# A change to a kernel

A Trainium2 kernel in raw Bass. Each change is traced through the code before it is run; then its result is given, and at the end why.

## The inputs

From the reference program:

~~~python
D_MODEL = 1024
BATCH = 1
SEQ = 256
DEPTH = 2
PLE_DIM = 256
N_MIXERS = 2
D_FF = 2816
FFN_HALF = 0.5
MLA_HEADS = 16
MLA_Q_RANK = 512
MLA_KV_RANK = 256
MLA_NOPE = 64
MLA_ROPE = 32
MLA_V = 64
ROPE_THETA = 10000.0
FOX_HEADS = 16
FOX_HEAD_DIM = 64
Q_BLOCK = 128
EPS = 1e-6
N_MLA_LAYERS = (DEPTH + N_MIXERS - 1) // N_MIXERS
N_FOX_LAYERS = DEPTH // N_MIXERS
DEPTH_2 = 1
BRANCH_W = D_MODEL // 2
POOL_WINDOWS = (2, 4, 8, 16)
N_POOL_GROUPS = len(POOL_WINDOWS)
POOL_GROUP_W = BRANCH_W // N_POOL_GROUPS
DILATED_GROUPS = ((128, 1), (512, 4), (2048, 16))
N_ATT_GROUPS = len(DILATED_GROUPS)
HEAD_DIM = 64
HEADS_PER_GROUP = BRANCH_W // HEAD_DIM
N_ATT_HEADS = N_ATT_GROUPS * HEADS_PER_GROUP
QKV_W = N_ATT_HEADS * HEAD_DIM
NUM_BUCKETS = 32
MAX_DISTANCE = 1024
IN_W = 2 * BRANCH_W + 3 * QKV_W + BRANCH_W + 2 * D_MODEL
RMS_EPS = 1e-6
NEG_INF = -1e30
_drawn_inputs = setup_inputs
def setup_inputs(seed=0):
    out = dict(first_inputs(seed))
    for name, value in second_inputs(seed + 1).items():
        if name != "x":
            out[name + "_2"] = value
    return out
def setup_inputs(seed=0):
    import zlib
    import numpy as np
    out = dict(_drawn_inputs(seed))
    spreads = {}
    factors = {'mla_g_q_lat': 3.292,
     'mla_g_qn': 3.404,
     'mla_g_kn': 3.43,
     'fox_g_qn': 3.068,
     'fox_g_kn': 2.706,
     'norm_gain_2': 3.971,
     'b_gate_2': 28.701,
     'rel_bias_2': 4.641,
     'pool_scale_2': 3.137}
    for name, (base, spread) in spreads.items():
        noise = np.random.default_rng([zlib.crc32(name.encode()), seed]).standard_normal(out[name].shape)
        drawn = base * np.exp(spread * noise) if base else spread * noise
        out[name] = __import__('jax').numpy.asarray(drawn.astype(out[name].dtype))
    for name, factor in factors.items():
        out[name] = (out[name] * factor).astype(out[name].dtype)
    return out
~~~

## The kernel

This version passes the check below. Parts that the changes do not touch are left out, as marked.

~~~python
from contextlib import ExitStack
import numpy as np
import concourse.bass as bass
from concourse import mybir
F32 = mybir.dt.float32
F32R = mybir.dt.float32r
BF16 = mybir.dt.bfloat16
I32 = mybir.dt.int32
ALU = mybir.AluOpType
ACT = mybir.ActivationFunctionType
AX = mybir.AxisListType.X
P = 128
# ... lines 13 to 19 left out
H = 16
QR, KVR, ROPE, NOPE = 512, 256, 32, 64
DQ = NOPE + ROPE
# ... lines 23 to 27 left out
RING = 4
GC = 2048
# ... lines 30 to 49 left out
def plan():
    sizes = {
# ... lines 52 to 55 left out
        "mla": (14, 12 + H, (H // 2 + 2, H // 2 + 2, H + 2, H + 1), (H + 2, H + 2, H + 2, H + 1)),
# ... lines 57 to 61 left out
    order = [("n0", "norm"), ("f0", "ffn_t"), ("n1", "norm"), ("mla", "mla"), ("n2", "norm"),
             ("f1", "ffn_p"), ("n3", "norm"), ("p0", "ple"), ("n4", "norm"), ("f2", "ffn"), ("n5", "norm"),
             ("fox", "fox"), ("n6", "norm"), ("f3", "ffn_p"), ("n7", "norm"), ("p1", "ple"), ("n8", "norm"),
             ("b2", "b2")]
    g = q = 0
    f, r = [0] * 4, [0] * 4
    at = {}
    for name, kind in order:
        at[name] = (g, q, tuple(f), tuple(r))
        dg, dq, df, dr = sizes[kind]
        g, q = g + dg, q + dq
        f = [a + b for a, b in zip(f, df)]
# ... lines 74 to 79 stand in the diff
HEADS = heads_at()
TABLE_AT = (2, 4, 6)
S_FILL = 10
OT_READS = tuple(HEADS["mla"][1][b] + H for b in range(4))
OT_FILLS = tuple(HEADS["mla"][0][b] + (H // 2, H // 2, H, H)[b] for b in range(4))
SHARE_FILLS = (2, 2, 1, 1)
B2_END = tuple(HEADS["b2"][1][b] + U_FILLS[b] + SHARE_FILLS[b] for b in range(4))
PAIRS = H // 2
MLA_KV, MLA_Q = (4, 7), (5, 6, 8, 9)
# ... lines 89 to 98 left out
def build(nc, I, out):
    with ExitStack() as ctx:
        def sem(name):
            return ctx.enter_context(nc.semaphore(name))
# ... lines 103 to 109 left out
        raw = sb("raw", [P, RING, GC])
        wh = sb("wh", [P, RING, GC], F32R)
        wl = sb("wl", [P, RING, GC], F32R)
# ... lines 113 to 141 left out
        fl = sb("fl", [P, 3, NT, H])
# ... lines 143 to 259 left out
        raw_in = [sem(f"raw_in{i}") for i in range(RING)]
# ... lines 261 to 264 left out
        hi_done = sem("hi_done")
        lo_done = sem("lo_done")
# ... lines 267 to 274 left out
        rstd_done = sem("rstd_done")
        xh_done = sem("xh_done")
        silu_done = sem("silu_done")
        ah_done = sem("ah_done")
        gate_done = sem("gate_done")
        lat_sq = sem("lat_sq")
        lat_rstd = sem("lat_rstd")
        lh_done = sem("lh_done")
        kv_ready = sem("kv_ready")
        h_half = sem("h_half")
# ... lines 285 to 290 stand in the diff
        heads_ss = sem("heads_ss")
        heads_rstd = sem("heads_rstd")
        heads_ready = sem("heads_ready")
        q_rotated = sem("q_rotated")
        max_done = sem("max_done")
        exp_done = sem("exp_done")
        rin_done = sem("rin_done")
        forget_exp = sem("forget_exp")
        forget_in = sem("forget_in")
        decay_out = sem("decay_out")
# ... lines 301 to 331 left out
        def columns(g):
            gm, gx = PLAN["mla"][0], PLAN["fox"][0]
# ... lines 334 to 337 left out
            return DK * H if g == gx + 2 else GC
# ... lines 339 to 341 left out
        def copy_kv(eng, fill, t, n):
# ... lines 343 to 345 left out
            for dst, part in ((dk, src[:, :, 0:NOPE]), (dv, src[:, :, NOPE:])):
                if eng is nc.scalar:
                    c = nc.scalar.activation(dst, part, ACT.Copy, scale=lrs[:, 1, t:t + 1])
# ... lines 349 to 352 left out
        def _(sp):
            def room(g, i=0):
                if g >= RING + 2:
                    sp.wait_ge(lo_done, g - RING - 1 + RING * i)
                elif g >= RING:
                    sp.wait_ge(piece_lo, 4 * (g - RING + 1))
            def fetch(g, parts, i=0):
                room(g, i)
                for dst, src in parts:
                    sp.dma_start(dst, src).then_inc(raw_in[g % RING], 16)
            def tall(g, w, row, col, n=512):
                dst = raw[:, g % RING, 0:4 * n].rearrange("p (k n) -> p k n", k=4)
                src = w[row:row + 512, col:col + n].rearrange("(k p) n -> p k n", p=P)
                fetch(g, [(dst[:, 2 * j:2 * j + 2, :], src[:, 2 * j:2 * j + 2, :]) for j in range(2)])
            def wide(g, w, row, col=0):
                dst = raw[:, g % RING, :].rearrange("p (k n) -> p k n", k=2)
                src = w[row:row + 256, col:col + D].rearrange("(k p) n -> p k n", p=P)
                fetch(g, [(dst[:, j:j + 1, :], src[:, j:j + 1, :]) for j in range(2)])
            def gate_up(g, w, k, c, i=0):
                dst = raw[:, g % RING, :].rearrange("p (k u n) -> p k u n", k=4, u=2)
                fetch(g, [(dst[:, :, j, :], w[512 * k:512 * k + 512, bass.ds(c * 256 + j * FF, 256)]
                           .rearrange("(k p) n -> p k n", p=P)) for j in range(2)], i)
            def ffn(name, w_in, w_out):
                g0 = PLAN[name][0]
                peel = 3 if g0 == 0 else 1
                for c in range(peel):
                    for k in range(2):
# ... lines 380 to 382 left out
                        for j in range(4 * k, 4 * k + 4):
                            sp.dma_start(raw[:, k, 512 * (j % 4):512 * (j % 4) + 512].rearrange("p (u n) -> p u n", u=2),
# ... lines 385 to 398 left out
            g = PLAN["mla"][0]
# ... lines 400 to 418 left out
            for n, c in enumerate(FOX_CHUNKS):
                for k in range(2):
                    tall(g + fox_group(n) + k, I["fox_w_in"][0], 512 * k, 512 * c)
                if n == 0:
                    dst = raw[:, (g + 2) % RING, 0:DK * H].rearrange("p (k n) -> p k n", k=DK)
# ... lines 424 to 442 left out
        def rows_ready(eng, r, t):
            if r == 0:
                eng.wait_ge(x_in[t], 16)
            elif r in (4, 8):
                eng.wait_ge(h_added, NT * (r // 4 - 1) + t + 1)
            else:
                q = {1: PLAN["f0"][1] + 12, 2: PLAN["mla"][1] + 11 + H, 3: PLAN["f1"][1] + 12,
# ... lines 450 to 469 left out
        OH = {"mla": 0, "fox": 4, "b2": 4 + PAIRS}
        @block.tensor
        def _(pe):
# ... lines 473 to 476 left out
            def wait_group(g, i=0):
                pe.wait_ge(lo_done, g - 1 + RING * i)
# ... lines 479 to 491 left out
            def tall_group(g, q, ah_, al_, k0, kts, n, first, last, x_wait=None):
                s = g % RING
                for k in range(kts):
# ... lines 495 to 497 left out
                    for t in range(NT):
                        mm = products(acc(q, t)[:, 0:n], ah_[:, k0 + k, t * P:(t + 1) * P],
                                      al_[:, k0 + k, t * P:(t + 1) * P],
                                      wh[:, s, k * n:(k + 1) * n], wl[:, s, k * n:(k + 1) * n],
# ... lines 502 to 661 left out
            def heads(ready):
# ... lines 663 to 701 left out
                def step(i):
# ... lines 703 to 710 left out
                def begin():
# ... lines 712 to 730 left out
            def turn_o(t, k):
                b, o = 2 * t + k % 2, (k // 2) * P
                pe.wait_ge(m_read[3], HEADS["mla"][1][3] + 2 * k + 2)
# ... lines 734 to 740 left out
            def o_high(k, first):
                wait_group(PLAN["mla"][0] + 10 + k // 2)
                pe.wait_ge(oh_done, OH["mla"] + k % 2 + 1)
# ... lines 744 to 816 left out
            begin, step = heads(mla_ready)
# ... lines 818 to 1188 left out
        def _(act):
            act.dma_start(ident[:, :], I["c_mats"][0]).then_inc(ident_in, 16)
            act.dma_start(gains[:, :], I["gains"]).then_inc(gains_in, 16)
            done = [2]
            def raw_at(g):
                return 32 * (g // RING + (g % RING >= 2))
            def piece(k):
                w = slice(512 * (k % 4), 512 * (k % 4) + 512)
                act.wait_ge(piece_in[k], 16)
                act.activation(wh[:, k // 4, w], raw[:, k // 4, w], ACT.Copy).then_inc(piece_hi, 1)
            def split(g, i=0):
                s, n = g % RING, columns(g)
                act.wait_ge(raw_in[s], raw_at(g) + 32 * i)
                if g >= RING:
                    act.wait_ge(w_used, g - RING + 1 + RING * i)
                act.activation(wh[:, s, 0:n], raw[:, s, 0:n], ACT.Copy).then_inc(hi_done, 1)
            def split_half(n):
                g = done[0]
                s, w = g % RING, slice(n * GC // 2, (n + 1) * GC // 2)
                act.wait_ge(raw_in[s], raw_at(g))
                act.wait_ge(w_used, g - RING + 1)
                e = act.activation(wh[:, s, w], raw[:, s, w], ACT.Copy)
                if n:
                    e.then_inc(hi_done, 1)
                    done[0] += 1
            def split_to(n):
                for g in range(done[0], min(n, NGROUPS)):
                    split(g)
                done[0] = max(done[0], min(n, NGROUPS))
            def split_halves():
                g = done[0]
                s = g % RING
                act.wait_ge(raw_in[s], raw_at(g))
                act.wait_ge(w_used, g - RING + 1)
                for n in range(2):
                    w = slice(n * GC // 2, (n + 1) * GC // 2)
                    act.activation(wh[:, s, w], raw[:, s, w], ACT.Copy).then_inc((hi_half, hi_done)[n], 1)
                done[0] += 1
# ... lines 1227 to 1230 left out
            def round_x(name, r, t, k):
# ... lines 1232 to 1238 left out
                act.activation(x_cols(xh, r, k, t), turned(r, k, t), ACT.Copy,
                               scale=gains[:, c:c + 1]).then_inc(xh_done, 1)
            def norm(name, r, before=None, gate=False):
                for t in range(NT):
# ... lines 1243 to 1250 left out
                    if r == 1 and t:
                        split_halves()
                        squares(r, 0)
                        split_to(done[0] + 1)
                        squares(r, 1)
                        continue
                    if r != 1 and t == (0 if r else NT - 1):
                        split_to(done[0] + 1)
# ... lines 1259 to 1263 left out
            def ffn(name, r):
                g0, q0, f0, _ = PLAN[name]
                def silus(c, i=0):
                    q, g = q0 + c, g0 + 2 * c + 1
                    for t in range(NT):
# ... lines 1269 to 1271 left out
                        act.activation(sg[:, c % 2, t, :], acc(q, t)[:, 0:256], ACT.Silu,
                                       scale=rstd[:, t:t + 1]).then_inc(silu_done, 1)
                def round_a(c, i=0):
                    b = c % 2
                    act.wait_ge(m_ready[b], f0[b] + c // 2 + 1 + i)
                    act.activation(ah[:, bass.ds(i * 4 + 2 * c, 2), :],
                                   M[:, b, :].rearrange("p (k n) -> p k n", k=2), ACT.Copy).then_inc(ah_done, 1)
# ... lines 1279 to 1294 left out
                done[0] = g0 + 2 * FCH + 2
                split_to(g0 + 2 * FCH + 3)
                round_a(FCH - 1)
                if name in ("f1", "f3"):
                    act.wait_ge(m_ready[2], f0[2] + 1)
                    act.activation(ph[:, :, :], M[:, 2, :].rearrange("p (k n) -> p k n", k=2), ACT.Copy)\
# ... lines 1301 to 1303 left out
            act.activation(rs[:, 0, 0:1], gains[:, 0:1], ACT.Copy)
# ... lines 1305 to 1309 left out
            g, q, f, r = PLAN["mla"]
            split_to(g + 4)
            for t in range(NT):
                tile_ready(act, q, t, g + 1)
                act.activation(lat[:, t, QR:QR + KVR], acc(q, t)[:, 0:KVR], ACT.Square, scale=scaled(1, t),
                               accum_out=lss[:, 1, t:t + 1]).then_inc(lat_sq, 1)
                act.activation(kpr[:, t, :], acc(q, t)[:, KVR:KVR + ROPE], ACT.Square, scale=rstd[:, t:t + 1],
                               accum_out=kss[:, t:t + 1]).then_inc(lat_sq, 1)
            def round_latents(ks):
                for k in ks:
                    act.wait_ge(m_ready[k // 2], f[k // 2] + 1)
                    c = G_QLAT + k
                    act.activation(lh[:, k, :], M[:, k // 2, (k % 2) * S:(k % 2 + 1) * S], ACT.Copy,
                                   scale=gains[:, c:c + 1]).then_inc(lh_done, 1)
# ... lines 1324 to 1326 left out
            for t in range(NT):
                tile_ready(act, q + 1, t, g + 3)
                act.activation(lat[:, t, 0:QR], acc(q + 1, t), ACT.Square, scale=rstd[:, t:t + 1],
# ... lines 1330 to 1345 left out
            def square_queries(c, t):
                w = slice(768 * c, 768 * c + 768)
                q = PLAN["mla"][1]
# ... lines 1349 to 1353 left out
            def queries(n):
# ... lines 1355 to 1357 left out
                act.activation(qn[:, 0, 384 * n:384 * n + 384], acc(fill, 0)[:, 0:384], ACT.Copy,
                               scale=lrs[:, 0, 0:1]).then_inc(acc_read[fill % 2], 1)
# ... lines 1360 to 1377 left out
            def heads():
                f, _ = HEADS["mla"]
                sq = PLAN["mla"][1] + S_FILL
                def copy_queries(i):
                    tb, tn = i % 2, i // 2
                    act.wait_ge(m_ready[tb], f[tb] + tn + 1)
                    if i >= 2:
                        act.wait_ge(acc_ready, sq + i - 1)
                    act.activation(qkT[0:DQ, i % 2, 0:S], M[0:DQ, tb, 0:S], ACT.Copy,
                                   scale=headg[0:DQ, 0:1]).then_inc(m_read[tb], 1)
                def exponentials(j):
                    act.wait_ge(max_done, j + 1)
                    if j >= 2:
                        act.wait_ge(m_ready[2], f[2] + j - 1)
                    for t, (a, b) in enumerate(((0, P), (P, 3 * P))):
                        act.activation(probs[:, j % 2, a:b], acc(sq + j, 0)[:, a:b], ACT.Exp,
                                       bias=nmx[:, t, j:j + 1], scale=hrs[:, t, j:j + 1],
                                       accum_out=rs[:, t, j:j + 1]).then_inc(acc_read[(sq + j) % 2], 1)
                def step(i):
                    if i < H:
                        copy_queries(i)
                    if 0 <= i - 1 < H:
                        exponentials(i - 1)
                def begin():
                    for i in range(3):
                        copy_queries(i)
                    exponentials(0)
                    copy_queries(3)
                    exponentials(1)
                    copy_queries(4)
                    exponentials(2)
                    square_queries(1, 0)
                    copy_queries(5)
                    exponentials(3)
                    square_queries(1, 1)
# ... lines 1413 to 1431 stand in the diff
            ffn("f1", 2)
            def ple(name, nname, r, after, r_after):
                g, q, _, _ = PLAN[name]
                def sigmoids(t):
                    for n in range(2):
                        tile_ready(act, q + n, t, g + 3)
                        act.activation(gate[:, t, 512 * n:512 * n + 512], acc(q + n, t), ACT.Sigmoid,
                                       scale=scaled(r, t)).then_inc(acc_read[(q + n) % 2], 1)
                norm(nname, r, lambda t: split_to(g + 4), True)
# ... lines 1441 to 1458 left out
            def even(i):
                if i < PAIRS:
                    act.wait_ge(m_ready[0], hf[0] + 2 * i + 1)
                    act.activation(qTf[:, :], M[:, 0, 0:S], ACT.Copy, scale=headg[:, 2:3]).then_inc(m_read[0], 1)
                if 0 <= i - 2 < PAIRS:
                    j = i - 2
                    act.wait_ge(m_ready[3], hf[3] + 2 * j + 2)
                    act.activation(of(j), M[:, 3, 0:S], ACT.Copy).then_inc(m_read[3], 1)
            def odd(i):
                if 0 <= i - 2 < PAIRS:
                    j = i - 2
                    act.wait_ge(m_read[2], hr[2] + 2 * j + 2)
                    act.activation(oh[:, j, :], of(j), ACT.Copy).then_inc(oh_done, 1)
                j = i - 1
                if 0 <= j < PAIRS:
                    act.wait_ge(m_ready[3], hf[3] + 2 * j + 1)
                    act.activation(pTf[:, 1, :], M[:, 3, 0:3 * P], ACT.Copy).then_inc(m_read[3], 1)
                if i < PAIRS:
                    for lane in range(2):
                        act.wait_ge(m_read[lane], hr[lane] + 2 * i + 2)
                        for t, (a, b) in enumerate(((0, P), (P, 3 * P))):
                            part = prf[:, i % 2, lane, a:b]
                            e = act.activation(part, part, ACT.Exp, scale=-1.0, bias=nmx[:, t, 2 * i + lane:2 * i + lane + 1],
# ... lines 1482 to 1487 left out
            for n, c in enumerate(FOX_CHUNKS):
                w, fill = fox_group(n), q + fox_fill(n)
                for k in range(2 if n else 0):
                    split_to(g + w + k + 3)
                    if n == 1 and k == 0:
                        act.wait_ge(m_read[3], r[3] + 1)
                        act.activation(fl[:, 1, :, :], fl[:, 0, :, :], ACT.Abs).then_inc(forget_exp, 1)
                        act.wait_ge(forget_exp, 1)
                        act.activation(fl[:, 1, :, :], fl[:, 1, :, :], ACT.Exp, scale=-1.0).then_inc(forget_exp, 1)
                        act.wait_ge(forget_exp, 2)
                        act.activation(fl[:, 1, :, :], fl[:, 1, :, :], ACT.Ln, bias=1.0).then_inc(forget_exp, 1)
                    for half in range(2):
                        attend((w + k, half))
                for t in range(NT):
# ... lines 1502 to 1504 left out
                    if c < 4:
# ... lines 1506 to 1508 left out
                        act.activation(sqf[:, m % 2, t, :], acc(fill, t), ACT.Square,
                                       scale=scaled(5, t)).then_inc(heads_sq, 1)
                    else:
                        act.activation(vf[:, t, 512 * (c - 4):512 * (c - 3)], acc(fill, t), ACT.Copy,
                                       scale=rstd[:, t:t + 1]).then_inc(acc_read[fill % 2], 1)
                    if n == 0:
                        if t == 0:
                            act.wait_ge(acc_read[q % 2], acc_reads(q - 2))
                        act.activation(qf[:, t, 0:512], acc(q, t), ACT.Copy).then_inc(acc_read[q % 2], 1)
            for n in range(FOX_REST, 2 * PAIRS + 4):
                (odd if n % 2 else even)(n // 2)
                if n in FOX_SPLITS:
                    split_to(g + 16 + FOX_SPLITS.index(n))
# ... lines 1522 to 1527 left out
            def even(i):
                if i < NU:
                    n = 256 if UNITS[i][0] == 0 else 512
                    act.wait_ge(m_ready[0], hf[0] + 2 * i + 1)
                    act.activation(qT2[:, 0:n], M[:, 0, 0:n], ACT.Copy, scale=HD ** -0.5).then_inc(m_read[0], 1)
                if i:
                    act.wait_ge(m_ready[3], hf[3] + i)
                    act.activation(pT2[:, 1, :], M[:, 3, :], ACT.Copy).then_inc(m_read[3], 1)
# ... lines 1536 to 1556 left out
            for c, (what, j) in enumerate(B2_CHUNKS):
                fill = q + B2_FILL[c]
                for k in range(2):
# ... lines 1560 to 1567 left out
                    if w == B2_COMBINE + 1:
                        act.wait_ge(shares, 1)
                        part = cmb[:, 1, :].rearrange("p (t g h) -> p t g h", t=NT, g=G3)
                        for n in range(G3):
                            act.activation(wide[n].rearrange("p t (h d) -> p t h d", d=HD),
                                           part[:, :, n, :].unsqueeze(3).to_broadcast([P, NT, H8, HD]), ACT.Copy)\
                               .then_inc(share_wide, 1)
                    if w == B2_COMBINE + 6:
                        pf = q + B2_YBT
                        for b in range(2):
                            act.wait_ge(acc_read[pf % 2], acc_reads(pf) - 1 + b)
                            act.activation(ybh[:, 2 * b:2 * b + 2, :], yt[:, 2 * b:2 * b + 2, :], ACT.Copy)\
                               .then_inc(oh_done, 1)
                    if k == 1:
                        for t in range(NT):
                            if what in ("q", "v"):
                                tile_ready(act, fill, t, g + w)
                                act.activation(qkv[:, j % 2, 0 if what == "q" else 2, t, :], acc(fill, t),
                                               ACT.Copy, scale=scaledp(t)).then_inc(acc_read[fill % 2], 1)
                            elif what in ("a_gate", "b_gp"):
                                tile_ready(act, fill, t, g + w)
                                act.activation((s_a if what == "a_gate" else s_b)[:, t, :], acc(fill, t),
                                               ACT.Silu, scale=scaledp(t)).then_inc(acc_read[fill % 2], 1)
                            elif what == "g":
# ... lines 1592 to 1596 left out
                if c == 10:
                    pf = q + B2_POOL
                    for t in range(NT):
                        tile_ready(act, pf, t, None)
                        act.activation(plT[:, 2 * t:2 * t + 2, :],
                                       acc(pf, t).rearrange("p (k n) -> p k n", k=2), ACT.Copy)\
                           .then_inc(acc_read[pf % 2], 1)
                if c == 12:
                    pf = q + B2_YAT
                    for k in range(4):
                        act.wait_ge(acc_ready, pf + 1)
                        act.activation(yah[:, k, :], acc(pf, k // 2)[:, (k % 2) * S:(k % 2 + 1) * S], ACT.Copy,
                                       scale=gains[:, G_POOL + k:G_POOL + k + 1]).then_inc(oh_done, 1)
            split_to(g + 39)
            for b in range(4):
# ... lines 1612 to 1615 left out
                act.activation(zh[:, b % 2::2, t * P:(t + 1) * P], M[:, b, :].rearrange("p (k n) -> p k n", k=4),
                               ACT.Copy).then_inc(oh_done, 1)
# ... lines 1618 to 1624 left out
            act.activation(hn[:, 1, 0:512], hn[:, 1, 0:512], ACT.Copy, scale=scaled(9, 1)).then_inc(y_done, 1)
# ... lines 1626 to 1628 left out
        def _(dve):
            done = [2]
# ... lines 1631 to 1633 left out
                ins.then_inc(v_step, 1)
                dve.wait_ge(v_step, steps[0])
            def piece(k):
                w = slice(512 * (k % 4), 512 * (k % 4) + 512)
                dve.wait_ge(piece_hi, k + 1)
                dve.tensor_tensor(wl[:, k // 4, w], raw[:, k // 4, w], wh[:, k // 4, w].bitcast(F32), ALU.subtract)\
                   .then_inc(piece_lo, 1)
            def split(g, i=0):
                s, n = g % RING, columns(g)
# ... lines 1643 to 1656 stand in the diff
                dve.wait_ge(hi_done, g - 1)
                e = dve.tensor_tensor(wl[:, s, w], raw[:, s, w], wh[:, s, w].bitcast(F32), ALU.subtract)
                if n:
                    e.then_inc(lo_done, 1)
                    done[0] += 1
            def split_to(n):
                for g in range(done[0], min(n, NGROUPS)):
                    split(g)
                done[0] = max(done[0], min(n, NGROUPS))
            def split_halves():
                g = done[0]
                s = g % RING
                for n in range(2):
                    w = slice(n * GC // 2, (n + 1) * GC // 2)
                    if n:
                        dve.wait_ge(hi_done, g - 1)
                    dve.tensor_tensor(wl[:, s, w], raw[:, s, w], wh[:, s, w].bitcast(F32), ALU.subtract)\
                       .then_inc((lo_half, lo_done)[n], 1)
                done[0] += 1
            def rest_x(name, r, t, k, n):
                dve.wait_ge(xh_done, NT * DK * r + n + 1)
                c = NORM_GAIN[r] + k
                dve.scalar_tensor_tensor(x_cols(xl, r, k, t), turned(r, k, t), gains[:, c:c + 1],
                                         x_cols(xh, r, k, t).bitcast(F32),
                                         ALU.mult, ALU.subtract).then_inc(m_read[place(r, k, t)[0]], 1)
# ... lines 1682 to 1691 left out
            def angles_reduced():
# ... lines 1693 to 1700 left out
                link(dve.tensor_scalar(turns[:, :, :], turns[:, :, :], big, None, ALU.add))
                link(dve.tensor_scalar(turns[:, :, :], turns[:, :, :], -big, None, ALU.add))
# ... lines 1703 to 1705 left out
                for part in (c1, c2, c3):
                    link(dve.scalar_tensor_tensor(ang[:, :, :], turns[:, :, :], -part, ang[:, :, :],
                                                  ALU.mult, ALU.add))
                link(dve.tensor_scalar(rc[:, 0, :, :], ang[:, :, :], float(np.pi / 2), None, ALU.add))
                link(dve.tensor_scalar(wrap[:, :, :], rc[:, 0, :, :], float(np.pi), -2.0 * float(np.pi),
                                       ALU.is_gt, ALU.mult))
                link(dve.tensor_tensor(rc[:, 0, :, :], rc[:, 0, :, :], wrap[:, :, :], ALU.add))
# ... lines 1713 to 1715 left out
            def head_constants():
# ... lines 1717 to 1720 left out
                for n, scale in enumerate((DQ ** -0.5, 1.0, -HD ** -0.5, 1.0)):
                    rows = HD if n < 2 else P
                    link(dve.tensor_scalar(headg[0:rows, n:n + 1], hraw[0:rows, n:n + 1], scale, None, ALU.mult))
# ... lines 1724 to 1736 left out
            def residual(q, g, scale, t):
                for n in range(2):
                    tile_ready(dve, q + n, t, g)
                    part = h[:, t, 512 * n:512 * n + 512]
                    dve.scalar_tensor_tensor(part, acc(q + n, t), scale, part, ALU.mult, ALU.add)\
                       .then_inc(acc_read[(q + n) % 2], 1)
            def next_norm(name, r, q, g, scale, more=1):
                if name == "n1":
                    at = TURN_AT[name]
                    residual(q, g, scale, 0)
                    for k in range(DK):
                        if k == at:
                            residual(q, g, scale, 1)
# ... lines 1750 to 1754 left out
                for t in range(NT):
                    residual(q, g, scale, t)
                    if t and more == 2:
                        dve.wait_ge(hi_done, done[0] - 1)
                        split_halves()
                        split_to(done[0] + 1)
                    rest(name, r, t)
                if more == 1:
                    split_to(done[0] + more)
            def ffn(name, r, after):
# ... lines 1765 to 1773 left out
                def rest_a(c, i=0):
                    b = c % 2
                    dve.wait_ge(ah_done, base + c + 1 + 2 * i)
                    dve.tensor_tensor(al[:, bass.ds(i * 4 + 2 * c, 2), :], pair(M[:, b, :]),
                                      ah[:, bass.ds(i * 4 + 2 * c, 2), :].bitcast(F32), ALU.subtract)\
# ... lines 1779 to 1794 left out
                done[0] = g0 + 2 * FCH + 2
                split_to(g0 + 2 * FCH + 3)
                rest_a(FCH - 1)
                if name in ("f1", "f3"):
                    dve.wait_ge(ph_done, 1 if name == "f1" else 2)
                    dve.tensor_tensor(pl[:, :, :], pair(M[:, 2, :]), ph[:, :, :].bitcast(F32), ALU.subtract)\
# ... lines 1801 to 1815 left out
            g, q, f, r = PLAN["mla"]
# ... lines 1817 to 1822 left out
            def rest_latents(ks):
                for k in ks:
# ... lines 1825 to 1827 left out
                    e = dve.scalar_tensor_tensor(ll[:, k, :], M[:, k // 2, (k % 2) * S:(k % 2 + 1) * S],
                                                 gains[:, c:c + 1], lh[:, k, :].bitcast(F32),
                                                 ALU.mult, ALU.subtract)
                    if k % 2:
                        e.then_inc(m_read[k // 2], 1)
            def rotate(eng, x1, x2, table, tmp, ln):
                for n, (x, c) in enumerate(((x1, 0), (x2, 1), (x1, 2), (x2, 3))):
                    ln(eng.tensor_tensor(tmp[n], x, table[c], ALU.mult))
                ln(eng.tensor_tensor(x1, tmp[0], tmp[1], ALU.subtract))
                ln(eng.tensor_tensor(x2, tmp[2], tmp[3], ALU.add))
# ... lines 1838 to 1846 left out
            def sum_keys(c, t):
                dve.wait_ge(heads_sq, 2 * NT * c + t + 1)
                o = hss[:, 2 + t, 8 * c:8 * c + 8]
                link(dve.tensor_reduce(o, heads3(sqb[:, t, 1024 * c:1024 * c + 512], NOPE), AX, ALU.add))
                dve.tensor_scalar(o, o, kss[:, t:t + 1], None, ALU.add).then_inc(heads_ss, 1)
            def sum_queries(c, t):
                dve.wait_ge(heads_sq, 2 * NT * c + NT + t + 1)
                dve.tensor_reduce(hss[:, t, 8 * c:8 * c + 8], heads3(sqb[:, t, 768 * c:768 * c + 768], DQ),
                                  AX, ALU.add).then_inc(heads_ss, 1)
# ... lines 1856 to 1899 left out
            def heads():
                f, r = HEADS["mla"]
                sq = PLAN["mla"][1] + S_FILL
# ... lines 1903 to 1933 left out
                def step(i):
# ... lines 1935 to 1942 left out
                def begin():
# ... lines 1944 to 1965 left out
                return begin, step
            def rest_rows(done, banks):
                for b in banks:
                    t = b // 2
                    dve.wait_ge(oh_done, done + b + 1)
                    dve.tensor_tensor(xl[:, b % 2::2, t * P:(t + 1) * P],
                                      M[:, b, :].rearrange("p (k n) -> p k n", k=4),
                                      xh[:, b % 2::2, t * P:(t + 1) * P].bitcast(F32), ALU.subtract)\
                       .then_inc(m_read[b], 1)
            def matrix_out(g, q, r, nname):
# ... lines 1976 to 1979 left out
                split_to(done[0] + 1)
                rest(nname, r, 1)
            begin, step = heads()
            begin()
            for i in range(6, H + 3):
                if i == H + 2:
                    rest_rows(OH["mla"], range(1))
                step(i)
                if i == 6:
# ... lines 1989 to 1998 stand in the diff
            def ple(name, nname, r, after):
                g, q, _, _ = PLAN[name]
                def embed(t, n, between=None):
                    fill = q + 2 + n
                    if t == 0:
                        dve.wait_ge(acc_ready, fill + 1)
                    elif n == 0:
                        dve.wait_ge(proj_ready, 1 if name == "p0" else 2)
                    else:
# ... lines 2008 to 2015 left out
                    e = dve.tensor_tensor(h[:, t, cols], h[:, t, cols], gate[:, t, cols], ALU.add)
                    if n:
                        e.then_inc(h_added, 1)
                    elif name == "p1":
# ... lines 2020 to 2036 left out
                split_to(done[0] + 1)
# ... lines 2038 to 2042 left out
            def sum_heads(m):
                for t in range(NT):
                    dve.wait_ge(heads_sq, 8 + 2 * m + t + 1)
                    dve.tensor_reduce(hss[:, t, 8 * (m % 2):8 * (m % 2) + 8], heads3(sqf[:, m % 2, t, :], HD),
                                      AX, ALU.add).then_inc(heads_ss, 1)
# ... lines 2048 to 2060 left out
            def part_at(n):
                if n - 1 in FOX_SPLITS:
                    split_half(0)
                    if n == FOX_SPLITS[-1] + 1:
                        split_half(1)
                elif n - 2 in FOX_SPLITS[:-1]:
                    split_half(1)
# ... lines 2068 to 2077 left out
            def odd(i):
# ... lines 2079 to 2085 left out
                if i < PAIRS:
# ... lines 2087 to 2090 left out
                    for lane in range(2):
# ... lines 2092 to 2094 left out
                        dve.tensor_tensor_reduce(pv[:, 0:P], M[:, lane, 0:P], decay[:, 1, head, :], 1.0, 3.0e38,
                                                 ALU.add, ALU.min, nmx[:, 0, head:head + 1])
                        dve.tensor_tensor_reduce(pv[:, P:3 * P].rearrange("p (t k) -> p t k", t=NT),
                                                 M[:, lane, P:3 * P].rearrange("p (t k) -> p t k", t=NT),
                                                 decay[:, :, head, :], 1.0, 3.0e38,
                                                 ALU.add, ALU.min, nmx[:, 1, head:head + 1])\
# ... lines 2101 to 2105 left out
                if 0 <= i - 2 < PAIRS:
                    j = i - 2
                    dve.wait_ge(oh_done, OH["fox"] + j + 1)
                    dve.tensor_tensor(ol[:, j, :], of(j), oh[:, j, :].bitcast(F32), ALU.subtract).then_inc(ol_done, 1)
# ... lines 2110 to 2120 left out
            for t in range(NT):
                e = dve.scalar_tensor_tensor(fl[:, 0, t, :], M[:, 3, t * H:(t + 1) * H], scaled(5, t), bf[:, :],
                                             ALU.mult, ALU.add)
            e.then_inc(m_read[3], 1)
            for n in range(1, 6):
                m = n - n // 3
                for k in range(2):
# ... lines 2128 to 2130 left out
                    if w == 3:
                        dve.wait_ge(forget_exp, 3)
                        for t in range(NT):
                            dve.scalar_tensor_tensor(fl[:, 2, t, :], fl[:, 0, t, :], 0.0, fl[:, 1, t, :],
                                                     ALU.min, ALU.subtract).then_inc(forget_in, 1)
                    if w == 4:
                        dve.wait_ge(m_ready[3], f[3] + 2)
                        dve.tensor_copy(fl[:, 0, :, :], M[:, 3, 0:2 * H].rearrange("p (t h) -> p t h", t=NT))\
# ... lines 2139 to 2162 left out
            def odd(i):
                if i < NU:
                    grp, n = UNITS[i]
                    for lane in range(2):
# ... lines 2167 to 2170 left out
                        if grp == 0:
# ... lines 2172 to 2174 left out
                            e = dve.tensor_tensor(pv, sc, wv, ALU.add)
                            pv = pv.rearrange(by, t=NT)
                        else:
# ... lines 2178 to 2182 left out
                            e = dve.tensor_tensor(pv, sc, wv.unsqueeze(2).to_broadcast([P, 2, NT, P]), ALU.add)
# ... lines 2184 to 2198 left out
            def combine():
# ... lines 2200 to 2208 left out
                for j in range(G3):
                    e = dve.tensor_tensor(c_in[:, :, j, :], low, nm[:, :, j, :], ALU.subtract)
# ... lines 2211 to 2213 left out
                link(dve.tensor_tensor(den, c_in[:, :, 0, :], c_in[:, :, 1, :], ALU.add))
                link(dve.tensor_tensor(den, den, c_in[:, :, 2, :], ALU.add))
# ... lines 2216 to 2219 left out
            def share(j):
                for b in range(2):
# ... lines 2222 to 2225 left out
                    if j:
# ... lines 2227 to 2229 left out
                        e = dve.tensor_tensor(to, to, o, ALU.add)
                    e.then_inc(m_read[m], 1)
            def gate_outputs():
# ... lines 2233 to 2238 left out
                for b in range(2):
                    dve.wait_ge(oh_done, OH["b2"] + 4 + b + 1)
                    dve.tensor_tensor(ybl[:, 2 * b:2 * b + 2, :], yt[:, 2 * b:2 * b + 2, :],
                                      ybh[:, 2 * b:2 * b + 2, :].bitcast(F32), ALU.subtract).then_inc(yb_done, 1)
            for c, (what, j) in enumerate(B2_CHUNKS):
                fill = q + B2_FILL[c]
                for k in range(2):
# ... lines 2246 to 2266 left out
                    if k == 1:
                        for t in range(NT):
# ... lines 2269 to 2272 left out
                            elif what == "g":
                                tile_ready(dve, fill, t, g + w)
                                dve.wait_ge(bg_in, 16)
                                dve.scalar_tensor_tensor(gts[:, t, 512 * j:512 * j + 512], acc(fill, t),
                                                         scaledp(t), bg[:, j, :], ALU.mult, ALU.add)\
# ... lines 2278 to 2285 left out
                if c == 12:
                    pf = q + B2_YAT
                    for k in range(4):
                        if k % 2 == 0:
                            dve.wait_ge(oh_done, OH["b2"] + k + 2)
                        e = dve.scalar_tensor_tensor(yal[:, k, :],
                                                     acc(pf, k // 2)[:, (k % 2) * S:(k % 2 + 1) * S],
                                                     gains[:, G_POOL + k:G_POOL + k + 1],
                                                     yah[:, k, :].bitcast(F32), ALU.mult, ALU.subtract)
# ... lines 2295 to 2305 left out
            for t in range(NT):
                for n in range(2):
# ... lines 2308 to 2313 left out
                    e = dve.tensor_tensor(mg[:, t, cols], mg[:, t, cols], orev[:, n, :], ALU.add)
# ... lines 2315 to 2317 left out
                for b in (2 * t, 2 * t + 1):
                    dve.wait_ge(oh_done, OH["b2"] + 6 + b + 1)
                    dve.tensor_tensor(zl[:, b % 2::2, t * P:(t + 1) * P],
                                      M[:, b, :].rearrange("p (k n) -> p k n", k=4),
                                      zh[:, b % 2::2, t * P:(t + 1) * P].bitcast(F32), ALU.subtract)\
# ... lines 2323 to 2329 left out
            for n, cols in enumerate(halves):
# ... lines 2331 to 2334 left out
                dve.tensor_tensor(h[:, 1, cols], acc(q + B2_OUT + n, 1), h[:, 1, cols], ALU.add)\
# ... lines 2336 to 2342 left out
        def _(pool):
# ... lines 2344 to 2348 left out
            def inverse_rms(dst, src, n, width, signal):
                link(pool.tensor_scalar(dst, src, 1.0 / width, EPS, ALU.mult, ALU.add))
# ... lines 2351 to 2374 left out
            for c in range(2):
# ... lines 2376 to 2378 left out
                for t in range(NT):
                    for n in (2 * c, 2 * c + 1):
                        fill = PLAN["mla"][1] + MLA_Q_FILL[n]
# ... lines 2382 to 2387 left out
                    for m, (x, j) in enumerate(((x1, 0), (x2, 1), (x1, 2), (x2, 3))):
                        e = pool.tensor_tensor(m4[m], x, tb[j], ALU.mult)
                    link(e)
                    pool.tensor_tensor(x1, m4[0], m4[1], ALU.subtract)
                    e = pool.tensor_tensor(x2, m4[2], m4[3], ALU.add)
                    if t:
                        e.then_inc(q_rotated, 1)
                    else:
                        link(e)
# ... lines 2397 to 2402 stand in the diff
            for j in range(NRUN):
                pool.dma_start(scratch[:, j, :, :], bass.AP(compact, 128 * j, [[TAB, H8], [0, RUN], [1, 128]]))\
                    .then_inc(table_wide, 16)
            for r in range(2, 6):
                norm(r)
            for c in range(4):
                for t in range(NT):
                    pool.wait_ge(heads_ss, 8 + 2 * c + t + 1)
                    o = hrs[:, t, 8 * (c % 2):8 * (c % 2) + 8]
                    link(pool.tensor_scalar(o, hss[:, t, 8 * (c % 2):8 * (c % 2) + 8], 1.0 / HD, EPS,
                                            ALU.mult, ALU.add))
# ... lines 2414 to 2474 left out
            link(pool.tensor_scalar(ssqh[:, 0:1], ssqh[:, 0:1], 1.0 / D, EPS, ALU.mult, ALU.add))
            pool.wait_ge(sq_done, NT * 9 + 2)
            link(pool.tensor_scalar(rstd[:, 1:2], ssqh[:, 1:2], 1.0 / D, ssqh[:, 0:1], ALU.mult, ALU.add))
# ... lines 2478 to 2525 left out
    feed, I = {}, {}
    for name, a in arrays.items():
        feed[f"in_{name}_dram"] = a
        I[name] = nc.dram_tensor(f"in_{name}_dram", a.shape, mybir.dt.from_np(a.dtype), kind="ExternalInput").ap()
# ... lines 2530 to 2533 left out
~~~

## The check

Each version is built for the chip and then run in the instruction-level simulator with its race detector on. The run must end, and the outputs must be finite and agree with the reference within bounds. A version can fail by a data race, a semaphore race, a deadlock, NaN or inf, wrong values, a read of memory that it has not written, or a refusal by the build. The simulator fills memory that was never written with NaN and refuses most reads of bytes that still belong to an earlier tile. The race detector takes semaphore waits and drains, with what follows from them, as order. Queue order serves between TensorE's matmuls and transposes, except in the row-tile case below; on another engine it does not order a compute instruction's write after an earlier compute instruction's read, whatever the distance. It also counts as data races, when nothing orders them, two engines on one PSUM bank and 32-partition quadrant, reads included; two matmuls from different row tiles of one tiling mode into one bank and quadrant; and two Pool instructions in which different Q7 cores both read or both write the same 16 partitions, the cores being counted from each operand's start partition. A wait on an engine's compute instruction covers its earlier compute instructions. Most reads of SBUF or PSUM bytes last written under another tensor's name are refused, padding included.

## Change 1, to the kernel above

~~~diff
--- before.py
+++ after.py
@@ -74,6 +74,7 @@
         r = [a + b for a, b in zip(r, dr)]
     return at, g
 PLAN, NGROUPS = plan()
+LANDED_AT = (12, 16, 18)
 def heads_at():
     before = {"mla": (1, 1, 1, 0), "fox": (0, 0, 0, 3), "b2": (0, 0, 0, 2)}
     return {n: tuple([a + b for a, b in zip(PLAN[n][x], before[n])] for x in (2, 3)) for n in before}
@@ -285,6 +286,8 @@
         out_half = sem("out_half")
         sq_half = sem("sq_half")
         early_y = sem("early_y")
+        neg_done = sem("neg_done")
+        wl_in = sem("wl_in")
         hi_half = sem("hi_half")
         lo_half = sem("lo_half")
         heads_sq = sem("heads_sq")
@@ -1413,19 +1416,25 @@
                     split_half(0)
                     exponentials(4)
                     split_half(1)
-                return begin, step
+                def step_weights(i):
+                    m, n = (i - 6) // 4, i % 2
+                    if i % 4 < 2 and i < 14:
+                        split_half(n)
+                    elif i < 16:
+                        s, w = (g + 11 + m) % RING, slice(n * GC // 2, (n + 1) * GC // 2)
+                        act.activation(wl[:, s, w], raw[:, s, w], ACT.Copy, scale=-1.0).then_inc(neg_done, 1)
+                return begin, step, step_weights
             def round_rows(fills):
                 for b in range(4):
                     act.wait_ge(m_ready[b], fills[b] + 1)
                     t = b // 2
                     act.activation(xh[:, b % 2::2, t * P:(t + 1) * P], M[:, b, :].rearrange("p (k n) -> p k n", k=4),
                                    ACT.Copy).then_inc(oh_done, 1)
-            begin, step = heads()
+            begin, step, step_weights = heads()
             begin()
             for i in range(6, H + 1):
                 step(i)
-                if i < 10:
-                    split_half(i % 2)
+                step_weights(i)
             round_rows(OT_FILLS)
             split_to(g + 16)
             norm("n2", 2)
@@ -1643,14 +1652,10 @@
                 dve.wait_ge(hi_done, g - 1 + RING * i)
                 dve.tensor_tensor(wl[:, s, 0:n], raw[:, s, 0:n], wh[:, s, 0:n].bitcast(F32), ALU.subtract)\
                    .then_inc(lo_done, 1)
-            def split_quarter(n):
-                g = done[0]
-                s, w = g % RING, slice(n * GC // 4, (n + 1) * GC // 4)
-                dve.wait_ge(hi_done, g - 1)
-                e = dve.tensor_tensor(wl[:, s, w], raw[:, s, w], wh[:, s, w].bitcast(F32), ALU.subtract)
-                if n == 3:
-                    e.then_inc(lo_done, 1)
-                    done[0] += 1
+            def landed(n):
+                dve.wait_ge(wl_in, 16 * n)
+                dve.memset(fl[:, 0, 0, 0:1], 0.0).then_inc(lo_done, 1)
+                done[0] += 1
             def split_half(n):
                 g = done[0]
                 s, w = g % RING, slice(n * GC // 2, (n + 1) * GC // 2)
@@ -1989,10 +1994,8 @@
                     scale_keys(1, 1)
                 elif i == 7:
                     sum_queries(1, 1)
-                elif i >= 8:
-                    split_quarter((i - 8) % 4)
-                if i == H + 2:
-                    split_quarter(3)
+                if i in LANDED_AT:
+                    landed(LANDED_AT.index(i) + 1)
             rest_rows(OH["mla"], range(1, 4))
             matrix_out(g + 10, q + 10 + H, 2, "n2")
             ffn("f1", 2, "n3")
@@ -2397,6 +2400,10 @@
                 for t in range(NT):
                     pool.wait_ge(heads_ss, 2 * NT * c + NT + t + 1)
                     inverse_rms(hrs[:, t, 8 * c:8 * c + 8], hss[:, t, 8 * c:8 * c + 8], 8, DQ, heads_rstd)
+            for n in range(3):
+                pool.wait_ge(neg_done, 2 * n + 2)
+                s = (PLAN["mla"][0] + 11 + n) % RING
+                pool.dma_start(wl[:, s, :], raw[:, s, :], accum_op=ALU.add).then_inc(wl_in, 16)
             pool.wait_ge(m_ready[3], PLAN["n2"][2][3])
             pool.wait_ge(table_out, 16)
             pool.dma_start(p_n[:, :, :], I["p"][0, 0].rearrange("(t p) n -> p t n", p=P)).then_inc(p_in, 16)
~~~

### Trace

1. The diff, hunk by hunk.
 - `LANDED_AT = (12, 16, 18)`: DVE step numbers.
 - Two semaphores, `neg_done` and `wl_in`.
 - ACT: the step 6 to 9 halves become `step_weights(i)`, which writes `wh` halves or `wl` halves, the latter with scale -1.0 and a `neg_done` increment.
 - DVE: `split_quarter` goes and `landed(n)` comes. It waits on `wl_in`, does a one-column memset in `fl`, and increments `lo_done`.
 - DVE head loop: quarters at i >= 8 go, and `landed` runs at 12, 16 and 18.
 - Pool: three accumulating DMAs raw -> `wl`, each after a `neg_done` wait and each adding 16 to `wl_in`.

2. ACT trips, with g the mla base. The old loop ran `split_half(i % 2)` at 6 to 9, which is two groups, and `begin` ends with one more. `split_to(g + 16)` follows, and old DVE trips 8 to 18 made three groups, g+11, g+12 and g+13. New trips:
 - i=6, 7: i%4 is 2, 3, m=0, so `wl` halves 0 and 1 of group g+11, `neg_done` 1 and 2.
 - i=8, 9: `split_half(0)` and `(1)` on g+12.
 - i=10, 11: m=1, `wl` of g+12, `neg_done` 3 and 4.
 - i=12, 13: `wh` of g+13.
 - i=14, 15: m=2, `wl` of g+13, `neg_done` 5 and 6.
 - i=16: i%4 is 0, but neither i<14 nor i<16 holds, so nothing.
 All three groups get both halves, and `done[0]` reaches g+14 as before.

3. Is the arithmetic right? `wh` is raw rounded to F32R. `wl` written by `Copy` with scale -1.0 into an F32R tile is minus that rounding, as rounding is symmetric in sign. Adding raw leaves raw minus `wh`, the same low part as the removed subtraction. The values hold once the DMA has landed.

4. Is the `wl` slot free when ACT overwrites it? For g+11 the slot was last group g+7's. `split_half` had waited `w_used >= g+11-RING+1`, that is g+8, so PE had finished with that slot, and PE had itself waited for DVE's earlier `lo_done`. Groups g+12 and g+13 have the same wait in their `split_half`, before the negation. Both halves of `raw` are present through the `raw_in` wait there. This closes.

5. Can SP refill `raw` while the DMA or ACT still reads it? `room` waits `lo_done` for the group RING earlier. That increment now comes from the memset behind `wl_in`, which the DMA raises at its end, and the DMA stands behind `neg_done`. ACT's reads of raw precede `neg_done`. So the chain is closed provided `wl_in >= 16*n` means DMA n has landed; step 8 takes that up.

6. Is the accumulating DMA legal? It is issued from Pool. The Trainium skill's DMA page gives accumulation and casting to SWDGE only, and treats a float32r destination with another source as a cast. Both tensors are SBUF, [P, GC], with one dim-0 walk, and no element is named twice. The skill does not say whether accumulation and this cast combine in one DMA. Nothing printed refuses it. The accumulate's read of `wl` follows ACT's write through `neg_done`: 2, 4 and 6 each cover both halves of their group.

7. Does the memset target clash? `fl[:, 0, 0, 0:1]` is F32 SBUF and DVE's to write. The printed uses of `fl` are in fox, where DVE rewrites plane 0 before ACT's `Abs` reads it. Memsets at 12, 16 and 18 write the same bytes on one engine with head steps between. No read of them is printed before the fox write. No value is lost.

8. Can different increments meet the wait `wl_in >= 16`? Pool issues DMA 0 once `neg_done` is 2 (ACT 7) and DMA 1 once it is 4 (ACT 11). Between them Pool has no wait on `wl_in`; its loop holds only the `neg_done` waits. DVE waits for 16 after its step 12. Does ACT step 11 depend on DVE passing that wait? `copy_queries(11)` needs `m_ready` for that query and `acc_ready, sq + 10`, and `exponentials(10)` needs `max_done` 11 and `m_ready[2]` for an earlier head. DVE's part of `step` is left out, but program order puts the wait after the whole of step 12. ACT itself sets no wait on `lo_done`. PE would have to wait for group g+11, but `o_high`, which waits for these groups, also waits for `oh_done` from `round_rows`, after ACT's loop. So nothing printed orders DMA 1 after the completion of DMA 0, or after DVE's first wait.

9. What does this mean on the semaphore? Each DMA raises it in 16 steps from engines that finish independently. The skill's DMA page warns that when two DMAs in flight share a semaphore, the wait for the earlier one can pass on the later one's increments, and asks for one semaphore per in-flight slot. It also says DMAs on one queue are not ordered in completion. Thus 16 can be, say, 12 from DMA 0 and 4 from DMA 1. DVE would then release `lo_done` for g+11 with part of `wl` still minus `wh`. The weights' DMA streams keep apart: `raw_in` has one semaphore per slot, with both DMAs of a group awaited together at 32, and `piece_in[k]` is one per piece.

10. The second wait, 32 at DVE 16. DMA 2 needs `neg_done` 6, from ACT 15, whose `exponentials(14)` needs `max_done` 15. That probably puts it after DVE's trip 12, but nothing makes it follow the 32 wait in trip 16. DMA 1 and DMA 2 can overlap there too. The last wait, 48, is the full total and is sound.

11. Deadlock? Pool's `heads_ss` waits need `sum_queries(1, 1)` at DVE 7, and then `neg_done` 2, 4 and 6 come from ACT 7, 11 and 15. DVE's waits at 12, 16 and 18 rely on those, and ACT 11 and 15 do not need the later DVE trips. Pool's following work waits on `m_ready[3]` for n2, later than the heads in any case. No cycle shows.

12. Weighing. Slots and halves close, values and raw reuse close only if each wait on `wl_in` proves that its DMA has landed, and deadlock finds no cycle. The fault is the shared `wl_in`: waits for 16 and 32 can be met by increments of different DMAs that nothing orders. It exists on the order alone, whatever the timing of a run, and a detector that follows waits should report it as a semaphore race before any wrong value appears. The doubts are whether the detector treats one Pool queue's DMAs as ordered, and how the build takes an accumulating DMA into F32R.

Verdict before the run: it fails with a semaphore race (chance of passing: 20 in 100).

### Result

The version failed with a semaphore race.

~~~text
SemaphoreRace: DVE (I-8905) waits for semaphore $154 wl_in >= 16, which can be met by Pool (I-10359) (incremented it to 16) and also by Pool (I-10361) (incremented it to 32): on hardware the wait may pass after either.
~~~

## Trying a fix

Steps 8 to 10 found this fault. I-8905 is likely the wait in landed(1), I-10359 and I-10361 the Pool DMAs for g+11 and g+12. Both raise the one wl_in, to 16 and to 32. A semaphore for each DMA cures all three waits.

~~~diff
--- before.py
+++ after.py
@@ -288,5 +288,5 @@
         early_y = sem("early_y")
         neg_done = sem("neg_done")
-        wl_in = sem("wl_in")
+        wl_in = [sem(f"wl_in{n}") for n in range(3)]
         hi_half = sem("hi_half")
         lo_half = sem("lo_half")
@@ -1654,5 +1654,5 @@
                    .then_inc(lo_done, 1)
             def landed(n):
-                dve.wait_ge(wl_in, 16 * n)
+                dve.wait_ge(wl_in[n - 1], 16)
                 dve.memset(fl[:, 0, 0, 0:1], 0.0).then_inc(lo_done, 1)
                 done[0] += 1
@@ -2404,5 +2404,5 @@
                 pool.wait_ge(neg_done, 2 * n + 2)
                 s = (PLAN["mla"][0] + 11 + n) % RING
-                pool.dma_start(wl[:, s, :], raw[:, s, :], accum_op=ALU.add).then_inc(wl_in, 16)
+                pool.dma_start(wl[:, s, :], raw[:, s, :], accum_op=ALU.add).then_inc(wl_in[n], 16)
             pool.wait_ge(m_ready[3], PLAN["n2"][2][3])
             pool.wait_ge(table_out, 16)
~~~

Each wl_in[n] now gets only the 16 increments of its own DMA, so a wait for 16 proves that this low part has landed, and the DMAs may still overlap. The patch adds two semaphores, and name wl_in0 stands near $154, which likely leaves room. The remaining risk is a hidden fault: the values of the accumulating DMA into F32R, or a race over fl in left-out lines. Chance of passing: 84 in 100.

The patched version passed the check.

The run confirms the patch: with one semaphore for each DMA, the check reports no race, and the values are within bounds. Of the three waits, the one for 48 was already sound, since it is the full total; the patch cures only those for 16 and 32. The patched version was not run on a chip. It cures the fault and adds no wait between the DMAs, so they may still overlap and the change keeps its whole aim, at the price of two more semaphores. The forecast's doubts over `fl` and the F32R values did not come true in the check.

## Why change 1 failed

The rule that decides the case is that, when a wait counts a DMA's increment, as here, another increment which it did not count is safe only when it is ordered after the wait or after the increments that the wait counted. The Trainium skill's DMA page asks accordingly for one semaphore per in-flight slot. Before the change no DMA wrote these low parts: `split_quarter` subtracted on DVE, and the last quarter's own instruction raised `lo_done`.

A chip would be exposed too: part of `wl` could still hold minus `wh` when the memset raises `lo_done`, and PE could multiply by it.

The trace in hindsight. Steps 8 and 9 decided it, and they hold. Step 10 expects the wait for 32 to be exposed as well; the message names only 16, so that is likely, not run. Step 8 rested partly on left-out lines of DVE's `step`. Two doubts are settled: for this wait on `wl_in` the checker does not take the increments of these two Pool DMAs as ordered, and the patched version shows that the build and simulator accept an accumulating DMA from `raw` into the F32R `wl` and that the outputs hold there. How a chip treats that DMA was not run.

To carry over. When a change issues several DMAs that increment one semaphore, check for each intermediate wait value that the next DMA is issued either only after that wait has passed or only after the DMAs that it counts have completed. Either order is enough, and the issuing queue supplies neither. Where both are missing, a semaphore for each DMA avoids the need for them.
